# A change to a kernel

A Trainium2 kernel in raw Bass. Each change is traced through the code before it is run; then its result is given, and at the end why.

## The inputs

From the reference program:

~~~python
D_MODEL = 1024
BATCH = 1
SEQ = 256
DEPTH = 2
HEAD_DIM = 64
ROPE_THETA = 10000.0
NORM_EPS = 1e-6
Q_BLOCK = 128
D_FF = 2816
A_HEADS = 4
IDX_HEADS = 4
IDX_DIM = 64
DSA_TOPK_MAX = 256
B_HEADS = 4
MOBA_BLOCK = 256
MOBA_TOPK = 3
C_HEADS = 8
C_GROUPS = 2
C_REP = C_HEADS // C_GROUPS
CMP_BLOCK = 32
CMP_STRIDE = 16
CMP_HIDDEN = 128
SLC_BLOCK = 64
SLC_TOPN = 16
WINDOW = 512
FORCE_SCORE = 1e30
N_BRANCH = 3
A_WIDTH = A_HEADS * HEAD_DIM
B_WIDTH = B_HEADS * HEAD_DIM
C_WIDTH = C_HEADS * HEAD_DIM
IN_SIZES = (A_WIDTH, 2 * HEAD_DIM, IDX_HEADS * IDX_DIM, IDX_DIM, IDX_HEADS, 3 * B_WIDTH, C_WIDTH, 6 * C_GROUPS * HEAD_DIM, 3 * C_HEADS, N_BRANCH * D_MODEL)
IN_COLS = sum(IN_SIZES)
kernel_name = 'hybrid_dsa_moba_nsa_macaron'
_drawn_inputs = setup_inputs
def setup_inputs(seed: int = 0) -> dict:
    key = jax.random.key(seed)
    k = jax.random.split(key, 22)
    L, D = DEPTH, D_MODEL
    def nrm(kk, shape, fan_in):
        return jax.random.normal(kk, shape, jnp.float32) * (fan_in ** -0.5)
    def gain(kk, shape):
        return 1.0 + 0.05 * jax.random.normal(kk, shape, jnp.float32)
    cmp_in = CMP_BLOCK * HEAD_DIM
    return {
        'x': jax.random.normal(k[0], (BATCH, SEQ, D), jnp.float32),
        'ffn1_norm': gain(k[1], (L, D)),
        'ffn1_w_gate': nrm(k[2], (L, D, D_FF), D),
        'ffn1_w_up': nrm(k[3], (L, D, D_FF), D),
        'ffn1_w_down': nrm(k[4], (L, D_FF, D), D_FF),
        'mix_norm': gain(k[5], (L, D)),
        'w_in': nrm(k[6], (L, D, IN_COLS), D),
        'cmp_pos_k': 0.1 * jax.random.normal(k[7], (L, CMP_BLOCK, HEAD_DIM), jnp.float32),
        'cmp_w1_k': nrm(k[8], (L, cmp_in, CMP_HIDDEN), cmp_in),
        'cmp_w2_k': nrm(k[9], (L, CMP_HIDDEN, HEAD_DIM), CMP_HIDDEN),
        'cmp_pos_v': 0.1 * jax.random.normal(k[10], (L, CMP_BLOCK, HEAD_DIM), jnp.float32),
        'cmp_w1_v': nrm(k[11], (L, cmp_in, CMP_HIDDEN), cmp_in),
        'cmp_w2_v': nrm(k[12], (L, CMP_HIDDEN, HEAD_DIM), CMP_HIDDEN),
        'w_branch_a': nrm(k[13], (L, A_WIDTH, D), A_WIDTH),
        'w_branch_b': nrm(k[14], (L, B_WIDTH, D), B_WIDTH),
        'w_branch_c': nrm(k[15], (L, C_WIDTH, D), C_WIDTH),
        'w_out': nrm(k[16], (L, D, D), D),
        'ffn2_norm': gain(k[17], (L, D)),
        'ffn2_w_gate': nrm(k[18], (L, D, D_FF), D),
        'ffn2_w_up': nrm(k[19], (L, D, D_FF), D),
        'ffn2_w_down': nrm(k[20], (L, D_FF, D), D_FF),
        'final_norm': gain(k[21], (D,)),
    }
def setup_inputs(seed=0):
    import zlib
    import numpy as np
    out = dict(_drawn_inputs(seed))
    spreads = {}
    factors = {'cmp_pos_k': 8.0}
    for name, (base, spread) in spreads.items():
        noise = np.random.default_rng([zlib.crc32(name.encode()), seed]).standard_normal(out[name].shape)
        drawn = base * np.exp(spread * noise) if base else spread * noise
        out[name] = jnp.asarray(drawn.astype(out[name].dtype))
    for name, factor in factors.items():
        out[name] = (out[name] * factor).astype(out[name].dtype)
    return out
~~~

## The kernel

This version passes the check below. Parts that the changes do not touch are left out, as marked.

~~~python
from contextlib import ExitStack
import numpy as np
import concourse.bass as bass
from concourse import mybir
F32 = mybir.dt.float32
F32R = mybir.dt.float32r
BF16 = mybir.dt.bfloat16
ALU = mybir.AluOpType
ACT = mybir.ActivationFunctionType
AX_X = mybir.AxisListType.X
ds = bass.ds
P = 128
SEQ, D, DFF, DEPTH = 256, 1024, 2816, 2
NT = SEQ // P
KD = D // P
HD = 64
EPS = 1e-6
ATT_SCALE = HD ** -0.5
IDX_SCALE = (4 * HD) ** -0.5
TOPK = SEQ // 4
NCMP, CMP_STRIDE, CMP_BLOCK = 15, 16, 32
CPAD = 16
BIG = 1e30
FILL = -3.0e38
TAKEN = -3.4e38
A_Q, A_K, A_V, I_Q, I_K, I_W = 0, 256, 320, 384, 640, 704
B_Q, B_K, B_V, C_Q = 708, 964, 1220, 1476
C_KC, C_VC, C_KS, C_VS, C_KW, C_VW, C_G, M_G = 1988, 2116, 2244, 2372, 2500, 2628, 2756, 2780
NPROJ = M_G
LASTU = NPROJ - 5 * 512
SLAB = 2048
FSTEP = 256
NSTEP = DFF // FSTEP
FFN_SLABS = 3 * NSTEP
MIX_SLABS = 33
LAYER_SLABS = 2 * FFN_SLABS + MIX_SLABS
M_CK, M_CV = 13, 14
S_CK, S_CV = FFN_SLABS + M_CK, FFN_SLABS + M_CV
LAYER_SPLITS = LAYER_SLABS - 2
M_BR, M_WO = 25, 29
QBLK = {"A": 0, "I": 2, "B": 4, "R": 6}
KBLK = {"A": 0, "I": 1, "B": 2, "S": 4, "W": 6}
NQB, NKB, NRB = 10, 8, 18
ROPE = {
# ... lines 45 to 51 left out
FILLS = [((0, 1), ("qs", 0), ("qs", 1)), ((2, 3), ("k", 0), ("q", 2)), ((4, 5), ("q", 3), ("k", 1)),
# ... lines 53 to 55 left out
NFILL = len(FILLS) + 2
T1 = 5
PAIRS = ["I", "C", "B", "S0", "S1", "W0", "W1", "A"]
NPOS = len(PAIRS) + 2
V_STEPS = 184
SETUP_WARM, SETUP_G = 1, 17
def build(nc, x_in, ffn1_w_gate, ffn1_w_up, ffn1_w_down, w_in, cmp_w1_k, cmp_w2_k, cmp_w1_v, cmp_w2_v,
# ... lines 63 to 65 left out
    with ctx:
        def sb(name, shape, dt=F32):
            return ctx.enter_context(nc.sbuf_tensor(name, shape, dt))
        def sem(name):
            return ctx.enter_context(nc.semaphore(name))
# ... lines 71 to 74 left out
        ht_hi = sb("ht_hi", [P, KD, SEQ], F32R)
        ht_lo = sb("ht_lo", [P, KD, SEQ], F32R)
# ... lines 77 to 83 left out
        gr = sb("gates", [P, NT * 3 * D])
# ... lines 85 to 128 left out
        ps = ctx.enter_context(nc.psum_tensor("ps", [P, 8, 512], F32))
# ... lines 130 to 167 left out
        gate_t = sem("gate_t")
# ... lines 169 to 174 left out
        ot_ps = sem("ot_ps")
        ot_h = sem("ot_h")
        y_ps = sem("y_ps")
# ... lines 178 to 180 left out
        def of(s):
            return s if isinstance(s, tuple) else (0, s)
        def slot(s):
            return of(s)[1] % 3
        def wait_raw(eng, l, s):
            i, c = of(s)
            eng.wait_ge(raw_in[c % 3], l * (32 * LAYER_SLABS // 3) + i * 32 + 32 * (c // 3 + 1))
        def wait_used(eng, l, s):
            i, c = of(s)
            eng.wait_ge(slab_used, l * LAYER_SLABS + i * 3 + (c + 1 + 3))
        def splits(c):
            return c - (c > S_CK) - (c > S_CV)
        def wait_hi(eng, l, s):
            i, c = of(s)
            eng.wait_ge(hi_done, l * LAYER_SPLITS + i * 3 + splits(c) + 1)
        def wait_lo(eng, l, s):
            i, c = of(s)
            eng.wait_ge(lo_done, l * LAYER_SPLITS + i * 3 + splits(c) + 1 + 3)
        def apart(eng):
            eng.sem_inc(waited, 1)
        def wait_step(eng, l, name):
            eng.wait_ge(v_step, l * V_STEPS + at_step[name])
        def score_views(t):
            if t == 0:
                return ps[:, 4, :].rearrange("p (h c) -> p h c", h=4)
            return ps[:, 2:4, :].rearrange("p b (h c) -> p (b h) c", h=2)
        def prob_view(b, t):
            a, w = (0, P) if t == 0 else (512, SEQ)
            return prob[:, b, a:a + 4 * w].rearrange("p (h c) -> p h c", h=4)
        def heads_of(pair):
            if pair == "A":
                return QBLK["A"], KBLK["A"], 0, lambda h: A_V, A_Q
            if pair == "I":
                return QBLK["I"], KBLK["I"], 0, None, None
            if pair == "B":
                return QBLK["B"], KBLK["B"], 1, lambda h: B_V + h * HD, B_Q
            g = int(pair[1])
            v = C_VS if pair[0] == "S" else C_VW
            return QBLK["R"] + 2 * g, KBLK[pair[0]] + g, 0, lambda h: v + g * HD, C_Q + g * 4 * HD
        PT_FILLS = [(0, 0), (1, 0), (1, 1)]
        def fills_before(e):
            return 0 if e <= 1 else 1 + 3 * (e - 2)
        PT_LAYER = fills_before(len(PAIRS))
        def act_parts(i):
            if isinstance(i, int) and i == NSTEP - 1:
                return [h[:, KD - 2:KD, :].rearrange("p j c -> p (j c)") for h in (ht_hi, ht_lo)]
            return [h[:, :, :].rearrange("p j c -> p (j c)") for h in (at_hi, at_lo)]
        PT_ACT = 1 + 2 * (len(PAIRS) - 2)
        def acts_before(e):
            return 0 if e <= 1 else 1 + 2 * (e - 2)
        def copy_fill(copy, f):
            bank = 4 + f % 4
            if f >= len(FILLS):
                v = f - len(FILLS)
                src = ps[:, bank, :].rearrange("p (g c) -> p g c", g=2)
                copy(kvs[0:64, v, :, :], src[0:64], 1.0)
                copy(kvs[64:P, v, :, 0:SEQ - 1], src[64:P, :, 1:SEQ], 1.0)
                return
            (k0, b0), (k1, b1) = FILLS[f][1:]
            if k0 == "n":
                copy(qn_t[:, b0:b0 + 2, :].rearrange("p b c -> p (b c)"), ps[:, bank, :], ATT_SCALE)
                return
            if k0 == k1 != "k":
                copy(q_t[:, b0:b0 + 2, :].rearrange("p b c -> p (b c)"), ps[:, bank, :], ATT_SCALE if k0 == "qs" else 1.0)
                return
            for j, (kind, b) in enumerate(FILLS[f][1:]):
                src = ps[:, bank, j * SEQ:(j + 1) * SEQ]
                if kind == "k":
                    copy(k_t[0:64, b, 0, :], src[0:64], 1.0)
# ... lines 250 to 252 left out
        def table_loads():
            for n, w in enumerate((cmp_w2_k, cmp_w2_k, cmp_w2_v)):
                yield w2_all[:, :, n, :], w.rearrange("l p d -> p l d")
            yield cos_s[:, :, :], cos_t.rearrange("(t p) c -> p t c", p=P)
            yield sin_s[:, :, :], sin_t.rearrange("(t p) c -> p t c", p=P)
        TABLE_DMAS = 5
        block = ctx.enter_context(nc.Block())
        @block.vector
        def _(dve):
            count = [0]
            def step(ins, name=None):
                count[0] += 1
                ins.then_inc(v_step, 1)
                if name is not None:
                    at_step[name] = count[0]
            def own(l):
                dve.wait_ge(v_step, l * V_STEPS + count[0])
            def convert(l, s, w=SLAB):
                wait_raw(dve, l, s)
                wait_hi(dve, l, s)
                i, c = of(s)
                wait_used(dve, l, (i, c - 3))
                n = slot(s)
                nc.vector.tensor_tensor(wlo[:, n, 0:w], raw[:, n, 0:w], whi[:, n, 0:w].bitcast(F32),
                                        ALU.subtract).then_inc(lo_done, 1)
            def prep(l, n, banks, blocks=range(4)):
                for k in [2 * b + j for b in blocks for j in range(2)]:
                    if k % 2 == 0:
                        dve.wait_ge(hth, (l * 3 + n) * KD + k + 2)
                    src = ps[:, banks[(k // 2) % 2], (k % 2) * SEQ:(k % 2 + 1) * SEQ]
                    nc.vector.scalar_tensor_tensor(ht_lo[:, k, :], src, gains[:, n * KD + k:n * KD + k + 1],
                                                   ht_hi[:, k, :].bitcast(F32), ALU.mult,
                                                   ALU.subtract).then_inc(htl, 1)
            def residual(l, n, bank0, factor, last_slab, banks=None):
                for g in range(4):
                    if g == 2 and banks:
# ... lines 289 to 300 left out
            def products(l, f, i):
                r = l * 2 + f
                for t in range(NT):
                    dve.wait_ge(silu_done, r * (2 * NSTEP) + i * 2 + t + 1)
                    if not (isinstance(i, int) and i == 0):
                        dve.wait_ge(at_ps, r * NSTEP + i)
                    bank = t + (6 if isinstance(i, int) and i == 0 else 0)
                    nc.vector.scalar_tensor_tensor(act[:, t, :], ps[:, bank, FSTEP:2 * FSTEP], rstd[:, t:t + 1],
                                                   sg[:, t, :], ALU.mult, ALU.mult).then_inc(act_done, 1)
            def act_rest(l, f, i):
                dve.wait_ge(ath, (l * 2 + f) * NSTEP + i + 1)
                hi, lo = act_parts(i)
                nc.vector.tensor_tensor(lo, ps[:, 2, :], hi.bitcast(F32), ALU.subtract).then_inc(atl, 1)
            def ffn(l, f):
                n, s0 = 2 * f, f * (FFN_SLABS + MIX_SLABS)
# ... lines 316 to 326 left out
                def one(i):
                    r, c = (0, 3 * i) if isinstance(i, int) else (i, 0)
                    convert(l, (r, s0 + c + 1))
                    convert(l, (r, s0 + c + 2))
                    products(l, f, i)
                    convert(l, (r, s0 + c + 3))
                    act_rest(l, f, i)
# ... lines 334 to 362 left out
            def fill_out(l, f):
                dve.wait_ge(fill_ps, l * NFILL + f + 1)
                copy_fill(lambda o, i, k: step(nc.vector.tensor_scalar(o, i, k, None, ALU.mult)), f)
                at_step["fill", f] = count[0]
            def cmp_windows(l):
                dve.wait_ge(fill_a, l * 7 + 7)
                dve.wait_ge(mix_ready, l * 2 + 2)
                own(l)
                for v in range(2):
                    for g in range(2):
                        for a in range(2):
                            win = kvs[:, v, g, 16 * a:16 * a + CMP_STRIDE * NCMP]\
                                .rearrange("p (n j r) -> p j n r", j=8, r=2)[:, :, :, 0]
                            o = cmpm[:, v, 8 * a:8 * a + 8, g * CPAD:g * CPAD + NCMP]
                            pb = pos_c[:, v, 8 * a:8 * a + 8].unsqueeze(2).broadcast_to([P, 8, NCMP])
                            step(nc.vector.tensor_tensor(o, win, pb, ALU.add), ("windows",))
# ... lines 379 to 396 left out
            def compressed_out(l):
                dve.wait_ge(cmp_ps, l * 2 + 2)
                src = ps[:, 7, 64:96].rearrange("p (g c) -> p g c", g=2)
                step(nc.vector.tensor_copy(kc_t[0:64, :, 0, :], src[0:64]))
                step(nc.vector.tensor_copy(kc_t[64:P, :, 1, :], src[64:P]), ("kc",))
                vb = ps[:, 7, 96:160].unsqueeze(1).broadcast_to([P, 8, HD])
                step(nc.vector.tensor_tensor(v_blk[:, :, :], vb, hsel[:, :].unsqueeze(2).broadcast_to([P, 8, HD]),
                                             ALU.mult), ("v_blk",))
            def maxima(l, e):
                pair, b = PAIRS[e], e % 2
                own(l)
                for t in range(NT):
                    dve.wait_ge(sc_ps, l * 16 + 2 * e + t + 1)
                    if pair == "C":
                        continue
                    step(nc.vector.tensor_reduce(nmax[:, b, 4 * t:4 * t + 4], score_views(t), AX_X, ALU.max,
                                                 negate=True), ("max", e))
                if pair == "C":
                    sc = ps[:, 4, 0:256].rearrange("p (h c) -> p h c", h=16)
                    step(nc.vector.tensor_reduce(nmax[:, b, :], sc, AX_X, ALU.max, negate=True))
                    own(l)
                    o = prob[:, b, 0:256].rearrange("p (h c) -> p h c", h=16)
                    step(nc.vector.tensor_tensor(o, sc, nmax[:, b, :].unsqueeze(2).broadcast_to([P, 16, CPAD]),
                                                 ALU.add), ("max", e))
# ... lines 421 to 460 left out
            def index_scores(l):
                dve.wait_ge(exp_done, l * len(PAIRS) + 1)
                for t in range(NT):
                    wv = work[:, 0:P] if t == 0 else work[:, P:3 * P]
                    for h in range(4):
                        own(l)
                        step(nc.vector.scalar_tensor_tensor(
                            wv, prob_view(0, t)[:, h, :], pr[:, t, I_W + h:I_W + h + 1],
                            cmask[:, t, 0:(t + 1) * P] if h == 0 else wv, ALU.mult, ALU.add), ("index",))
# ... lines 470 to 479 left out
                    own(l)
                    step(nc.vector.tensor_scalar(sel_b[:, :], work[:, :], TAKEN, -BIG, ALU.not_equal, ALU.mult),
                         ("selected",))
            def branch_out(l, br, order, pieces=range(4)):
                for g in pieces:
                    half, t = g // 2, g % 2
                    if g < 3:
                        dve.wait_ge(y_ps, l * 9 + order * 3 + g + 1)
                    else:
                        wait_used(dve, l, FFN_SLABS + (M_BR, M_BR + 2, M_BR + 3)[order])
                    dve.wait_ge(gate_ready, l * 12 + 4 * br + 2 * half + t + 1)
                    gv = gate[:, t, br, half * 512:(half + 1) * 512]
                    bank = g + (4 if order == 1 else 0)
                    step(nc.vector.tensor_tensor(gv, ps[:, bank, :], gv, ALU.mult), ("gated", br, g))
                    if order == 2:
                        own(l)
                        dve.wait_ge(zsum, l * 4 + g + 1)
                        step(nc.vector.tensor_tensor(gv, gv, gate[:, t, 1, half * 512:(half + 1) * 512],
                                                     ALU.add), ("z", g))
            def turned_rest(l, n):
                k, bank = 2 * (n % 4), 4 + n % 4
                dve.wait_ge(ot_h, l * 8 + n + 1)
                step(nc.vector.tensor_tensor(ht_lo[:, k:k + 2, :].rearrange("p k c -> p (k c)"), ps[:, bank, :],
                                             ht_hi[:, k:k + 2, :].rearrange("p k c -> p (k c)").bitcast(F32),
                                             ALU.subtract), ("turned", n))
            def mixer(l):
                S = FFN_SLABS
# ... lines 507 to 521 left out
                convert(l, S + 15)
                compress(l)
                convert(l, S + 16)
                rounds = [0, 1, 3, 2, 3, 3, 4, 0, 0, 0]
                done = 0
                for e in range(NPOS):
                    if 1 <= e - 2:
                        normed(l, e - 2)
                    if 2 <= e - 1 < len(PAIRS):
                        dve.wait_ge(pt_ps, l * PT_LAYER + fills_before(e - 1) + 2)
                        dve.wait_ge(o_ps, l * 7 + e - 2)
                        step(nc.vector.tensor_copy(p_t[:, 1, :], ps[:, 6, :]), ("pt", e - 1))
                    if e == 1:
                        compressed_out(l)
                    if 0 < e < len(PAIRS):
                        maxima(l, e)
                    if e == 1:
                        index_scores(l)
                    convert(l, S + 17 + e)
                    for _ in range(rounds[e]):
                        select_round(l, done)
                        done += 1
                assert done == 16
                for n in range(4):
                    turned_rest(l, n)
                convert(l, S + 27)
                branch_out(l, 1, 0)
                convert(l, S + 28)
                convert(l, S + 29)
                branch_out(l, 2, 1)
                branch_out(l, 0, 2, range(0, 3))
                turned_rest(l, 4)
                branch_out(l, 0, 2, range(3, 4))
                turned_rest(l, 5)
                convert(l, S + 30)
                for n in range(6, 8):
                    turned_rest(l, n)
                for m in range(31, 34):
                    convert(l, S + m)
                residual(l, 1, 0, 1.0, S + 32, (4, 5))
            dve.sem_inc(lo_done, 3)
            nc.vector.memset(k_t[:, :, :, :], 0.0).then_inc(setup_v, 1)
            dve.wait_ge(setup_pe, 1)
            nc.vector.tensor_copy(cols[:, :], ps[:, 0, 0:112]).then_inc(setup_v, 1)
            dve.wait_ge(setup_g, SETUP_G)
            convert(0, 0)
# ... lines 568 to 579 left out
        def _(pool):
            n = [0]
            def step(ins):
                n[0] += 1
                ins.then_inc(setup_g, 1)
            def own():
                pool.wait_ge(setup_g, n[0])
# ... lines 587 to 618 left out
            def layer_gains(l):
                nc.gpsimd.tensor_copy(gains.rearrange("p (n k) -> p n k", n=3),
                                      cols[:, 0:48].rearrange("p (n c) -> p n c", n=3)[:, :, ds(l * KD, KD)])\
                    .then_inc(cur_ready, 1)
            def mixer_constants(l):
                pool.wait_ge(tables_in, TABLE_DMAS * 16)
                nc.gpsimd.tensor_copy(pos_c, cols[:, 48:112].rearrange("p (v c) -> p v c", v=2)[:, :, ds(l * 16, 16)])\
                    .then_inc(mix_ready, 1)
                nc.gpsimd.tensor_copy(cur[:, 3 * KD + 32:].unsqueeze(1),
                                      w2_all[:, ds(l, 1), :, :].rearrange("p a b c -> p a (b c)"))\
                    .then_inc(mix_ready, 1)
            def norm(p):
                pool.wait_ge(ssq_done, p * NT + NT)
                apart(pool)
                nc.gpsimd.tensor_scalar(msq[:, :], ssq[:, :], 1.0 / D, EPS, ALU.mult, ALU.add).then_inc(rstd_ready, 1)
                pool.wait_ge(rstd_ready, p * 3 + 1)
                nc.gpsimd.tensor_tensor(rstd[:, :], msq[:, :], mhalf[:, :], ALU.pow).then_inc(rstd_ready, 1)
                pool.wait_ge(rstd_ready, p * 3 + 2)
                apart(pool)
                nc.gpsimd.tensor_scalar(hrstd[:, :], rstd[:, :], 0.5, None, ALU.mult).then_inc(rstd_ready, 1)
            with pool.Fori(0, DEPTH) as l:
                pool.wait_ge(htl, l * 3 * KD)
                layer_gains(l)
                norm(l * 3)
                mixer_constants(l)
                norm(l * 3 + 1)
                for w in range(6):
                    for t in range(NT):
                        pool.wait_ge(gate_t, l * 12 + 2 * w + t + 1)
                        apart(pool)
                        gv = gate[:, t, w // 2, (w % 2) * 512:(w % 2 + 1) * 512]
                        nc.gpsimd.tensor_scalar(gv, gv, 0.5, 0.5, ALU.mult, ALU.add).then_inc(gate_ready, 1)
                for g in range(4):
                    half, t = g // 2, g % 2
                    wait_step(pool, l, ("gated", 2, g))
                    a, b = (gate[:, t, br, half * 512:(half + 1) * 512] for br in (1, 2))
                    nc.gpsimd.tensor_tensor(a, a, b, ALU.add).then_inc(zsum, 1)
# ... lines 656 to 658 left out
            apart(pool)
            nc.gpsimd.tensor_scalar(msq[:, :], last_ms[:, 0:2], EPS, None, ALU.add).then_inc(rstd_ready, 1)
            for t in range(NT):
                pool.wait_ge(ssq_done, p * NT + 3 + t)
# ... lines 663 to 669 left out
        def _(eng):
# ... lines 671 to 675 left out
            def convert(l, s, w=SLAB):
                wait_raw(eng, l, s)
                i, c = of(s)
                wait_used(eng, l, (i, c - 3))
                n = slot(s)
                nc.scalar.activation(whi[:, n, 0:w], raw[:, n, 0:w], ACT.Copy).then_inc(hi_done, 1)
            def squares(p):
                for t in range(NT):
                    nc.scalar.activation(p_t[:, t, :].bitcast(BF16), x[:, t, :], ACT.Square,
                                         accum_out=ssq[:, t:t + 1]).then_inc(ssq_done, 1)
            def prep(l, n, banks, blocks=range(4)):
                for k in [2 * b + j for b in blocks for j in range(2)]:
                    eng.wait_ge(xt_ps, (l * 3 + n) * 4 + k // 2 + 1)
                    src = ps[:, banks[(k // 2) % 2], (k % 2) * SEQ:(k % 2 + 1) * SEQ]
                    nc.scalar.activation(ht_hi[:, k, :], src, ACT.Copy,
                                         scale=gains[:, n * KD + k:n * KD + k + 1]).then_inc(hth, 1)
                if 3 in blocks:
                    squares(l * 3 + n)
            def silu(l, f, i, first):
                r, s0 = l * 2 + f, f * (FFN_SLABS + MIX_SLABS)
                wait_used(eng, l, s0 + 1 if first else s0 + 3 * i if isinstance(i, int) else (i, s0))
                for t in range(NT):
                    if not first:
                        eng.wait_ge(act_done, r * (2 * NSTEP) + i * 2 + t - 1)
                    nc.scalar.activation(sg[:, t, :], ps[:, t + (6 if first else 0), 0:FSTEP], ACT.Silu,
                                         scale=rstd[:, t:t + 1]).then_inc(silu_done, 1)
            def act_round(l, f, i):
                eng.wait_ge(at_ps, (l * 2 + f) * NSTEP + i + 1)
                nc.scalar.activation(act_parts(i)[0], ps[:, 2, :], ACT.Copy).then_inc(ath, 1)
# ... lines 705 to 721 left out
                def one(i):
                    r, c = (0, 3 * i) if isinstance(i, int) else (i, 0)
                    convert(l, (r, s0 + c + 1))
                    convert(l, (r, s0 + c + 2))
                    silu(l, f, i, False)
                    convert(l, (r, s0 + c + 3))
                    act_round(l, f, i)
# ... lines 729 to 733 left out
            def project_out(l, u):
                w = 512 if u < 5 else LASTU
                wait_used(eng, l, FFN_SLABS + (2 * u + 1 if u < 5 else 10))
                for t in range(NT):
                    nc.scalar.activation(pr[:, t, u * 512:u * 512 + w], ps[:, 2 * (u % 2) + t, 0:w], ACT.Copy,
                                         scale=rstd[:, t:t + 1]).then_inc(proj_done, 1)
            def gates(l, w):
                wait_used(eng, l, FFN_SLABS + (12 if w == 0 else 16 + 2 * (w - 1)))
                for t in range(NT):
                    nc.scalar.activation(gate[:, t, w // 2, (w % 2) * 512:(w % 2 + 1) * 512], ps[:, t, :], ACT.Tanh,
                                         scale=hrstd[:, t:t + 1]).then_inc(gate_t, 1)
            def exps(l, e):
                pair, b = PAIRS[e], e % 2
                if pair == "I":
                    for t in range(NT):
                        eng.wait_ge(sc_ps, l * 16 + 2 * e + t + 1)
                        ins = nc.scalar.activation(prob_view(b, t), score_views(t), ACT.Relu, scale=IDX_SCALE)
                    ins.then_inc(exp_done, 1)
                    return
                wait_step(eng, l, ("max", e))
                if pair == "C":
                    pv = prob[:, b, 0:256]
                    nc.scalar.activation(pv, pv, ACT.Exp).then_inc(exp_done, 1)
                    return
                if e == 2:
                    wait_step(eng, l, ("index",))
                for t in range(NT):
                    for h in range(4):
                        ins = nc.scalar.activation(prob_view(b, t)[:, h, :], score_views(t)[:, h, :], ACT.Exp,
                                                   bias=nmax[:, b, 4 * t + h:4 * t + h + 1],
                                                   accum_out=den[:, b, 4 * t + h:4 * t + h + 1])
                ins.then_inc(exp_done, 1)
            def prob_out(l, e, f):
                eng.wait_ge(pt_ps, l * PT_LAYER + fills_before(e) + f + 1)
                if e > 1:
                    eng.wait_ge(o_ps, l * 7 + e - 1)
                w = 256 if PAIRS[e] == "C" else 512
                nc.scalar.activation(p_t[:, f, 0:w], ps[:, 5, 0:w], ACT.Copy).then_inc(pt_a, 1)
            def turned(l, n):
                k, bank = 2 * (n % 4), 4 + n % 4
                eng.wait_ge(ot_ps, l * 8 + n + 1)
                nc.scalar.activation(ht_hi[:, k:k + 2, :].rearrange("p k c -> p (k c)"), ps[:, bank, :],
                                     ACT.Copy).then_inc(ot_h, 1)
            def mixer(l):
                S = FFN_SLABS
# ... lines 779 to 788 left out
                for f in range(0, NFILL, 2):
                    eng.wait_ge(fill_ps, l * NFILL + f + 1)
                    copy_fill(lambda o, i, k: copied.append(nc.scalar.activation(o, i, ACT.Copy, scale=k)), f)
                    copied.pop().then_inc(fill_a, 1)
                    copied.clear()
                gates(l, 0)
                convert(l, S + 15)
                wait_step(eng, l, ("gelu arg",))
                nc.scalar.activation(hid3[:, :], hid2[:, :], ACT.Tanh, scale=0.7978845608028654).then_inc(gelu_t, 1)
                convert(l, S + 16)
                for e in range(NPOS):
                    if e in (2, 4, 6, 8):
                        gates(l, e // 2)
                    if 1 <= e - 1 < len(PAIRS):
                        prob_out(l, e - 1, 0)
                    convert(l, S + 17 + e)
                    if 2 <= e - 1 < len(PAIRS):
                        prob_out(l, e - 1, 2)
                    if e < len(PAIRS):
                        exps(l, e)
                gates(l, 5)
                for n in range(4):
                    turned(l, n)
                for m in range(27, 30):
                    convert(l, S + m)
                for n in range(4, 6):
                    turned(l, n)
                convert(l, S + 30)
                for n in range(6, 8):
                    turned(l, n)
                for m in range(31, 35):
                    convert(l, S + m)
            def warm_up():
                nc.scalar.activation(warm[:, :], mhalf[:, 0:1], ACT.Copy).then_inc(warmed, 1)
            copied = []
            eng.wait_ge(setup_g, SETUP_WARM)
# ... lines 825 to 839 left out
        def _(pe):
            def three(o, xh, xl, wh, wl, start, stop):
                nc.tensor.matmul(o, xh, wh, start=start, stop=False)
                nc.tensor.matmul(o, xh, wl, start=False, stop=False)
                return nc.tensor.matmul(o, xl, wh, start=False, stop=stop)
            def ready(l, s):
                wait_hi(pe, l, s)
                wait_lo(pe, l, s)
            def prep(l, n, banks, blocks=range(4)):
                for b in blocks:
                    pe.wait_ge(x_new, (l * 3 + n) * 4 + 2 * (b // 2) + 2)
                    if b >= 2:
                        pe.wait_ge(htl, (l * 3 + n) * KD + 2 * (b - 1))
                    for j in range(2):
                        for t in range(NT):
                            ins = nc.tensor.transpose(ps[:, banks[b % 2], j * SEQ + t * P:j * SEQ + (t + 1) * P],
                                                      x[:, t, (2 * b + j) * P:(2 * b + j + 1) * P], ident[:, :])
                    ins.then_inc(xt_ps, 1)
            def wide(l, s, k0, nk, banks, width, kstart, kstop, first=False, n=0, halfway=None):
                ready(l, s)
                wv = whi[:, slot(s), 0:nk * width].rearrange("p (k c) -> p k c", k=nk)
                wr = wlo[:, slot(s), 0:nk * width].rearrange("p (k c) -> p k c", k=nk)
                for kk in range(nk):
                    k = k0 + kk
                    if halfway and kk == nk // 2:
                        halfway()
                    if first:
                        pe.wait_ge(htl, (l * 3 + n) * KD + k + 1)
                    for t in range(NT):
                        ins = three(ps[:, banks[t], 0:width], ht_hi[:, k, t * P:(t + 1) * P],
                                    ht_lo[:, k, t * P:(t + 1) * P], wv[:, kk, :], wr[:, kk, :],
                                    k == kstart, k == kstop)
                ins.then_inc(slab_used, 1)
            def tall(l, s, hi, lo, k0, bank0, start, stop, signal=None, between={}):
                ready(l, s)
                wv = whi[:, slot(s), :].rearrange("p (j c) -> p j c", j=2)
                wr = wlo[:, slot(s), :].rearrange("p (j c) -> p j c", j=2)
                for g in range(4):
                    half, t = g // 2, g % 2
                    if g in between:
                        between[g]()
                    for j in range(2):
                        ins = three(ps[:, bank0 + g, :], hi[:, k0 + j, t * P:(t + 1) * P],
                                    lo[:, k0 + j, t * P:(t + 1) * P], wv[:, j, half * 512:(half + 1) * 512],
                                    wr[:, j, half * 512:(half + 1) * 512], start and j == 0, stop and j == 1)
                    if g == 3:
                        ins.then_inc(slab_used, 1)
                    elif signal is not None:
                        ins.then_inc(signal, 1)
            def gate_up(l, f, i, first=False, halfway=None):
                r, s0 = l * 2 + f, f * (FFN_SLABS + MIX_SLABS)
                if not first:
                    pe.wait_ge(act_done, r * (2 * NSTEP) + i * 2)
                for a in range(2):
                    s = s0 + a if first else s0 + 3 * i - 1 + a if isinstance(i, int) else (i, s0 - 1 + a)
                    wide(l, s, 4 * a, 4, (6, 7) if first else (0, 1), 512, 0, KD - 1, first, 2 * f,
                         halfway if a == 0 else None)
            def turn(l, f, i):
                r = l * 2 + f
                pe.wait_ge(act_done, r * (2 * NSTEP) + i * 2 + 2)
                for j in range(2):
                    for t in range(NT):
                        ins = nc.tensor.transpose(ps[:, 2, j * SEQ + t * P:j * SEQ + (t + 1) * P],
                                                  act[:, t, j * P:(j + 1) * P], ident[:, :])
                ins.then_inc(at_ps, 1)
            def down(l, f, i, s, start=False, between={}):
                pe.wait_ge(atl, (l * 2 + f) * NSTEP + i + 1)
                if isinstance(i, int) and i == NSTEP - 1:
                    tall(l, s, ht_hi, ht_lo, KD - 2, 4, False, True, sub_out, between)
                else:
                    tall(l, s, at_hi, at_lo, 0, 4, start, False, None, between)
# ... lines 911 to 953 left out
            def compress(l, v):
                s = FFN_SLABS + M_CK + v
                wait_raw(pe, l, s)
                w1 = raw[:, slot(s), :].rearrange("p (j c) -> p j c", j=16)
                for j in range(16):
                    ins = nc.tensor.matmul(ps[:, 7, 32 * v:32 * v + 32], w1[:, j, :], cmpm[:, v, j, :],
                                           start=j == 0, stop=j == 15)
                ins.then_inc(slab_used, 1)
            def scores(l, e):
                pair = PAIRS[e]
                if e:
                    pe.wait_ge(exp_done, l * len(PAIRS) + e)
                qb, kb, kstep, _, _ = heads_of(pair) if pair != "C" else (0,) * 5
                if pair == "A":
# ... lines 968 to 1000 left out
            def turn_probs(l, e, f):
                pair, b = PAIRS[e], e % 2
                if f == 0:
                    pe.wait_ge(exp_done, l * len(PAIRS) + e + 1)
                if pair == "C":
                    for t in range(NT):
                        ins = nc.tensor.transpose(ps[:, 5, t * P:(t + 1) * P], prob[:, b, t * P:(t + 1) * P],
                                                  ident[:, :])
                    ins.then_inc(pt_ps, 1)
                    return
                if f == 1 and PAIRS[e - 1] == "C":
                    wait_step(pe, l, ("norm", e - 1))
                if f == 2:
                    pe.wait_ge(pt_a, l * PT_ACT + acts_before(e) + 1)
                t, kt = PT_FILLS[f]
                for h in range(4):
                    ins = nc.tensor.transpose(ps[:, 6 if f == 1 else 5, h * P:(h + 1) * P],
                                              prob_view(b, t)[:, h, kt * P:(kt + 1) * P], ident[:, :])
                ins.then_inc(pt_ps, 1)
            def weighted(l, e):
                pair = PAIRS[e]
                pe.wait_ge(pt_a, l * PT_ACT + acts_before(e + 1))
                if e > 1:
                    wait_step(pe, l, ("pt", e))
                    wait_step(pe, l, ("norm", e - 1))
                if pair == "C":
                    for t in range(NT):
                        ins = nc.tensor.matmul(ps[:, 7 - t, :], p_t[:, 0, t * P:(t + 1) * P],
                                               v_blk[:, :, :].rearrange("p h c -> p (h c)"), start=True, stop=True)
                    ins.then_inc(o_ps, 1)
                    return
                vcol = heads_of(pair)[3]
                for t in range(NT):
                    for h in range(4):
                        for f, (ft, kt) in enumerate(PT_FILLS):
                            if ft != t:
                                continue
                            ins = nc.tensor.matmul(ps[:, 7, (t * 4 + h) * HD:(t * 4 + h + 1) * HD],
                                                   p_t[:, f, h * P:(h + 1) * P],
                                                   pr[:, kt, vcol(h):vcol(h) + HD], start=kt == 0, stop=kt == t,
                                                   skip_group_check=True)
                ins.then_inc(o_ps, 1)
            def turn_out(l, n):
                for j in range(2):
                    for t in range(NT):
                        k = 2 * (n % 4) + j
                        if n < 4:
                            c0 = (B_Q + k * P) if k < 2 else (C_Q + (k - 2) * P) if k < 6 else (A_Q + (k - 6) * P)
                            src = pr[:, t, c0:c0 + P]
                        else:
                            src = gate[:, t, 0, k * P:(k + 1) * P]
                        ins = nc.tensor.transpose(ps[:, 4 + n % 4, j * SEQ + t * P:j * SEQ + (t + 1) * P], src,
                                                  ident[:, :])
                ins.then_inc(ot_ps, 1)
            def mixer(l):
                S = FFN_SLABS
                for u in range(5):
# ... lines 1058 to 1060 left out
                    for a in range(2):
                        wide(l, S + 2 * u + a, 4 * a, 4, banks, 512, 0, KD - 1, u == 0, 1,
                             (lambda: prep(l, 1, (2, 3), [2, 3])) if u == a == 0 else None)
                pe.wait_ge(proj_done, l * 12 + 8)
                wide(l, S + 10, 0, KD, (2, 3), LASTU, 0, KD - 1)
                wait_step(pe, l, ("rope", 3))
                for f in range(T1):
                    if f == 0:
                        pe.wait_ge(proj_done, l * 12 + 10)
                    fill(l, f)
                wide(l, S + 11, 0, 4, (0, 1), 512, 0, KD - 1)
                pe.wait_ge(proj_done, l * 12 + 12)
                wait_step(pe, l, ("rope", 5))
                for f in range(T1, NFILL):
                    fill(l, f)
                wide(l, S + 12, 4, 4, (0, 1), 512, 0, KD - 1)
                wait_step(pe, l, ("windows",))
                compress(l, 0)
                compress(l, 1)
                def compressed():
                    wait_step(pe, l, ("hidden",))
                    nc.tensor.matmul(ps[:, 7, 64:96], w2k, hid[:, 0:32], start=True, stop=True).then_inc(cmp_ps, 1)
                    nc.tensor.matmul(ps[:, 7, 96:160], hid_v[:, :, :].rearrange("p h c -> p (h c)"), w2v, start=True,
                                     stop=True).then_inc(cmp_ps, 1)
                wait_step(pe, l, ("fill", 9))
                pe.wait_ge(fill_a, l * 7 + 7)
                for e in range(NPOS):
                    if e == 1:
                        wait_step(pe, l, ("v_blk",))
                    if 1 <= e - 1 < len(PAIRS):
                        turn_probs(l, e - 1, 0)
                        if e - 1 > 2:
                            turn_probs(l, e - 1, 1)
                    if e < len(PAIRS):
                        scores(l, e)
                    if e - 1 == 2:
                        turn_probs(l, e - 1, 1)
                    if 2 <= e - 1 < len(PAIRS):
                        turn_probs(l, e - 1, 2)
                    if e % 2 == 0:
                        pe.wait_ge(gate_t, l * 12 + e + 2)
                    wide(l, S + 15 + e, 4 * (e % 2), 4, (0, 1), 512, 0, KD - 1)
                    if e == 0:
                        compressed()
                    if 1 <= e - 1 < len(PAIRS):
                        weighted(l, e - 1)
                wait_step(pe, l, ("norm", len(PAIRS) - 1))
                for n in range(4):
                    turn_out(l, n)
                pe.wait_ge(gate_t, l * 12 + 12)
                wait_step(pe, l, ("turned", 0))
                tall(l, S + 25, ht_hi, ht_lo, 0, 0, True, True, y_ps)
                wait_step(pe, l, ("turned", 3))
                tall(l, S + 26, ht_hi, ht_lo, 2, 4, True, False)
                tall(l, S + 27, ht_hi, ht_lo, 4, 4, False, True, y_ps)
                wait_step(pe, l, ("gated", 1, 3))
                def turn_z(n):
                    wait_step(pe, l, ("z", 1 if n < 6 else 3))
                    turn_out(l, n)
                tall(l, S + 28, ht_hi, ht_lo, 6, 0, True, True, y_ps, {3: lambda: turn_z(4)})
                turn_z(5)
                wait_step(pe, l, ("gated", 0, 3))
                for a in range(4):
                    if a == 1:
                        turn_z(6)
                        turn_z(7)
                    wait_step(pe, l, ("turned", 4 + a))
                    if a < 3:
                        tall(l, S + 29 + a, ht_hi, ht_lo, 2 * a, 0, a == 0, False)
                    else:
                        tall(l, S + 32, ht_hi, ht_lo, 6, 0, False, True, sub_out,
                             {3: lambda: prep(l, 2, (4, 5), [0])})
                prep(l, 2, (4, 5), [1])
            pe.sem_inc(slab_used, 3)
            pe.wait_ge(rows_in, 16)
            pe.wait_ge(setup_g, 5)
            nc.tensor.transpose(ps[:, 0, 0:112], rows[:, :], ident[0:112, 0:112]).then_inc(setup_pe, 1)
            with pe.Fori(0, DEPTH) as l:
                ffn(l, 0)
                mixer(l)
                ffn(l, 1)
        @block.sync
        def _(sp):
            def load(l, s, parts):
                i, c = of(s)
                before = c - 3
                if before in (S_CK, S_CV):
                    wait_used(sp, l, before)
                else:
                    b = splits(before) if before >= 0 else before
                    sp.wait_ge(lo_done, l * LAYER_SPLITS + i * 3 + b + 1 + 3)
                for dst, src in parts:
                    sp.dma_start(dst, src).then_inc(raw_in[slot(s)], 16)
            def rows_cols(w, l, r0, nk, c0, n):
                v = w[ds(l, 1), ds(r0, nk * P), ds(c0, n)]
                return v.rearrange("a (k p) c -> p (a k) c", p=P)
            def slab(s, nk):
                return lambda w: raw[:, slot(s), 0:nk * w].rearrange("p (k c) -> p k c", k=nk)
            def load_gate_up(l, s, wg, wu, a, col):
                v = slab(s, 4)(512)
                load(l, s, [(v[:, :, 0:FSTEP], rows_cols(wg, l, 512 * a, 4, col, FSTEP)),
                            (v[:, :, FSTEP:], rows_cols(wu, l, 512 * a, 4, col, FSTEP))])
            def load_halves(l, s, w, r0, nk, c0, n):
                v = slab(s, nk)(n)
                h = nk // 2
                load(l, s, [(v[:, 0:h, :], rows_cols(w, l, r0, h, c0, n)),
                            (v[:, h:nk, :], rows_cols(w, l, r0 + h * P, h, c0, n))])
            def ffn(l, f, wg, wu, wd):
                s0 = f * (FFN_SLABS + MIX_SLABS)
                for a in range(2):
                    load_gate_up(l, s0 + a, wg, wu, a, 0)
                with sp.Fori(1, NSTEP) as i:
                    for a in range(2):
                        load_gate_up(l, (i, s0 - 1 + a), wg, wu, a, i * FSTEP)
                    load_halves(l, (i, s0 + 1), wd, i * FSTEP - FSTEP, 2, 0, D)
                load_halves(l, s0 + FFN_SLABS - 1, wd, DFF - FSTEP, 2, 0, D)
            def mixer(l):
                S = FFN_SLABS
# ... lines 1179 to 1206 left out
_INS = ["x", "ffn1_w_gate", "ffn1_w_up", "ffn1_w_down", "w_in", "cmp_w1_k", "cmp_w2_k", "cmp_w1_v", "cmp_w2_v",
        "w_branch_a", "w_branch_b", "w_branch_c", "w_out", "ffn2_w_gate", "ffn2_w_up", "ffn2_w_down", "final_norm"]
_ROWS = ["ffn1_norm", "mix_norm", "ffn2_norm", "cmp_pos_k", "cmp_pos_v"]
def rope_tables():
    half = HD // 2
    inv = np.float32(10000.0) ** (-np.arange(half, dtype=np.float32) / np.float32(half))
    ang = np.arange(SEQ, dtype=np.float32)[:, None] * inv[None, :].astype(np.float32)
    c, s = np.cos(ang).astype(np.float32), np.sin(ang).astype(np.float32)
    return np.concatenate([c, c], 1), np.concatenate([-s, s], 1)
def kernel(**inputs):
# ... lines 1217 to 1223 left out
    for name, a in given:
        arrays[f"in_{name}_dram"] = a
        args.append(nc.dram_tensor(f"in_{name}_dram", a.shape, mybir.dt.from_np(a.dtype), kind="ExternalInput").ap())
    args.append(nc.dram_tensor("out_0_dram", (1, SEQ, D), F32, kind="ExternalOutput").ap())
# ... lines 1228 to 1231 left out
~~~

## The check

Each version is built for the chip and then run in the instruction-level simulator with its race detector on. The run must end, and the outputs must be finite and agree with the reference within bounds. A version can fail by a data race, a semaphore race, a deadlock, NaN or inf, wrong values, a read of memory that it has not written, or a refusal by the build. The simulator fills memory that was never written with NaN and refuses most reads of bytes that still belong to an earlier tile. The race detector takes semaphore waits and drains, with what follows from them, as order. Queue order serves between TensorE's matmuls and transposes, except in the row-tile case below; on another engine it does not order a compute instruction's write after an earlier compute instruction's read, whatever the distance. It also counts as data races, when nothing orders them, two engines on one PSUM bank and 32-partition quadrant, reads included; two matmuls from different row tiles of one tiling mode into one bank and quadrant; and two Pool instructions in which different Q7 cores both read or both write the same 16 partitions, the cores being counted from each operand's start partition. A wait on an engine's compute instruction covers its earlier compute instructions. Most reads of SBUF or PSUM bytes last written under another tensor's name are refused, padding included.

## Change 1, to the kernel above

~~~diff
--- before.py
+++ after.py
@@ -221,6 +221,8 @@
         def fills_before(e):
             return 0 if e <= 1 else 1 + 3 * (e - 2)
         PT_LAYER = fills_before(len(PAIRS))
+        def y_bank(g):
+            return (g + 2) % 4
         def act_parts(i):
             if isinstance(i, int) and i == NSTEP - 1:
                 return [h[:, KD - 2:KD, :].rearrange("p j c -> p (j c)") for h in (ht_hi, ht_lo)]
@@ -489,7 +491,7 @@
                         wait_used(dve, l, FFN_SLABS + (M_BR, M_BR + 2, M_BR + 3)[order])
                     dve.wait_ge(gate_ready, l * 12 + 4 * br + 2 * half + t + 1)
                     gv = gate[:, t, br, half * 512:(half + 1) * 512]
-                    bank = g + (4 if order == 1 else 0)
+                    bank = (y_bank(g), 4 + g, g)[order]
                     step(nc.vector.tensor_tensor(gv, ps[:, bank, :], gv, ALU.mult), ("gated", br, g))
                     if order == 2:
                         own(l)
@@ -531,7 +533,7 @@
                         dve.wait_ge(pt_ps, l * PT_LAYER + fills_before(e - 1) + 2)
                         dve.wait_ge(o_ps, l * 7 + e - 2)
                         step(nc.vector.tensor_copy(p_t[:, 1, :], ps[:, 6, :]), ("pt", e - 1))
-                    if e == 1:
+                    if e == 0:
                         compressed_out(l)
                     if 0 < e < len(PAIRS):
                         maxima(l, e)
@@ -547,12 +549,13 @@
                 convert(l, S + 27)
                 branch_out(l, 1, 0)
                 convert(l, S + 28)
+                branch_out(l, 2, 1, range(0, 2))
                 convert(l, S + 29)
-                branch_out(l, 2, 1)
+                branch_out(l, 2, 1, range(2, 4))
                 branch_out(l, 0, 2, range(0, 3))
                 turned_rest(l, 4)
+                turned_rest(l, 5)
                 branch_out(l, 0, 2, range(3, 4))
-                turned_rest(l, 5)
                 convert(l, S + 30)
                 for n in range(6, 8):
                     turned_rest(l, n)
@@ -806,9 +809,11 @@
                         prob_out(l, e - 1, 2)
                     if e < len(PAIRS):
                         exps(l, e)
+                turned(l, 0)
+                turned(l, 1)
                 gates(l, 5)
-                for n in range(4):
-                    turned(l, n)
+                turned(l, 2)
+                turned(l, 3)
                 for m in range(27, 30):
                     convert(l, S + m)
                 for n in range(4, 6):
@@ -870,7 +875,7 @@
                                     ht_lo[:, k, t * P:(t + 1) * P], wv[:, kk, :], wr[:, kk, :],
                                     k == kstart, k == kstop)
                 ins.then_inc(slab_used, 1)
-            def tall(l, s, hi, lo, k0, bank0, start, stop, signal=None, between={}):
+            def tall(l, s, hi, lo, k0, bank0, start, stop, signal=None, between={}, bank_of=lambda g: g):
                 ready(l, s)
                 wv = whi[:, slot(s), :].rearrange("p (j c) -> p j c", j=2)
                 wr = wlo[:, slot(s), :].rearrange("p (j c) -> p j c", j=2)
@@ -879,7 +884,7 @@
                     if g in between:
                         between[g]()
                     for j in range(2):
-                        ins = three(ps[:, bank0 + g, :], hi[:, k0 + j, t * P:(t + 1) * P],
+                        ins = three(ps[:, bank0 + bank_of(g), :], hi[:, k0 + j, t * P:(t + 1) * P],
                                     lo[:, k0 + j, t * P:(t + 1) * P], wv[:, j, half * 512:(half + 1) * 512],
                                     wr[:, j, half * 512:(half + 1) * 512], start and j == 0, stop and j == 1)
                     if g == 3:
@@ -1082,6 +1087,10 @@
                     nc.tensor.matmul(ps[:, 7, 64:96], w2k, hid[:, 0:32], start=True, stop=True).then_inc(cmp_ps, 1)
                     nc.tensor.matmul(ps[:, 7, 96:160], hid_v[:, :, :].rearrange("p h c -> p (h c)"), w2v, start=True,
                                      stop=True).then_inc(cmp_ps, 1)
+                def outputs_turned():
+                    wait_step(pe, l, ("norm", len(PAIRS) - 1))
+                    turn_out(l, 0)
+                    turn_out(l, 1)
                 wait_step(pe, l, ("fill", 9))
                 pe.wait_ge(fill_a, l * 7 + 7)
                 for e in range(NPOS):
@@ -1099,34 +1108,35 @@
                         turn_probs(l, e - 1, 2)
                     if e % 2 == 0:
                         pe.wait_ge(gate_t, l * 12 + e + 2)
-                    wide(l, S + 15 + e, 4 * (e % 2), 4, (0, 1), 512, 0, KD - 1)
                     if e == 0:
                         compressed()
+                    wide(l, S + 15 + e, 4 * (e % 2), 4, (0, 1), 512, 0, KD - 1,
+                         halfway=outputs_turned if e == NPOS - 1 else None)
                     if 1 <= e - 1 < len(PAIRS):
                         weighted(l, e - 1)
-                wait_step(pe, l, ("norm", len(PAIRS) - 1))
-                for n in range(4):
-                    turn_out(l, n)
-                pe.wait_ge(gate_t, l * 12 + 12)
+                turn_out(l, 2)
+                turn_out(l, 3)
                 wait_step(pe, l, ("turned", 0))
-                tall(l, S + 25, ht_hi, ht_lo, 0, 0, True, True, y_ps)
+                tall(l, S + 25, ht_hi, ht_lo, 0, 0, True, True, y_ps,
+                     {2: lambda: pe.wait_ge(gate_t, l * 12 + 12)}, bank_of=y_bank)
                 wait_step(pe, l, ("turned", 3))
                 tall(l, S + 26, ht_hi, ht_lo, 2, 4, True, False)
                 tall(l, S + 27, ht_hi, ht_lo, 4, 4, False, True, y_ps)
                 wait_step(pe, l, ("gated", 1, 3))
-                def turn_z(n):
-                    wait_step(pe, l, ("z", 1 if n < 6 else 3))
-                    turn_out(l, n)
-                tall(l, S + 28, ht_hi, ht_lo, 6, 0, True, True, y_ps, {3: lambda: turn_z(4)})
-                turn_z(5)
-                wait_step(pe, l, ("gated", 0, 3))
+                def turn_z(*banks):
+                    for n in banks:
+                        wait_step(pe, l, ("z", 1 if n < 6 else 3))
+                        turn_out(l, n)
+                tall(l, S + 28, ht_hi, ht_lo, 6, 0, True, True, y_ps, {3: lambda: turn_z(4, 5)})
                 for a in range(4):
                     if a == 1:
-                        turn_z(6)
-                        turn_z(7)
+                        turn_z(6, 7)
                     wait_step(pe, l, ("turned", 4 + a))
-                    if a < 3:
-                        tall(l, S + 29 + a, ht_hi, ht_lo, 2 * a, 0, a == 0, False)
+                    if a == 0:
+                        tall(l, S + 29, ht_hi, ht_lo, 0, 0, True, False, None,
+                             {3: lambda: wait_step(pe, l, ("gated", 0, 3))})
+                    elif a < 3:
+                        tall(l, S + 29 + a, ht_hi, ht_lo, 2 * a, 0, False, False)
                     else:
                         tall(l, S + 32, ht_hi, ht_lo, 6, 0, False, True, sub_out,
                              {3: lambda: prep(l, 2, (4, 5), [0])})
~~~

### Trace

1. Hunks in order.
 - (a) `y_bank(g)`: g 0,1,2,3 gives 2,3,0,1.
 - (b) `branch_out`: order 0 reads bank `y_bank(g)`; orders 1 and 2 keep 4+g and g.
 - (c) Vector: `compressed_out` moves from e=1 to e=0 (bank 7, `kc_t`, `v_blk`, `cmp_ps`).
 - (d) Vector: `branch_out(l, 2, 1)` is split around `convert(l, S + 29)`; `turned_rest(l, 5)` moves ahead of piece 3 of the last branch.
 - (e) Scalar: `turned(l, 0)` and `turned(l, 1)` move ahead of `gates(l, 5)`.
 - (f) `tall` gains `bank_of`, default identity.
 - (g) PE: `compressed()` moves before the e=0 `wide`; `turn_out` 0 and 1 run halfway through the e=9 `wide`; the wait on `gate_t` moves to g=2 of slab S+25.
 - (h) PE: `turn_z(4, 5)` runs inside slab S+28; the wait on ("gated",0,3) moves to g=3 of slab S+29.

2. Counts. Do moved steps break `V_STEPS = 184` or a name's index? Every `step` call survives once, so the total per layer stays. `at_step` is filled as the vector block is traced, before the PE block, so "turned",5, ("gated",0,3) and ("z",3) take their new positions. Between `compressed_out`'s old and new places stand only `convert` (no `v_step`) and zero selection rounds (`rounds[0]` is 0); "kc" and "v_blk" keep their numbers.

3. (c) and `compressed()`: is there a cycle? Vector at e=0 waits `cmp_ps >= l*2+2`. PE reaches `compressed()` after scores(l,0), `gate_t >= l*12+2` and "hidden". `gates(l, 0)` precedes all this on Scalar. "hidden" is presumably set by the vector's `compress(l)`, whose body is left out; that call stands before the loop in either version. The vector's `convert(l, S + 17)` now follows `compressed_out`, but the PE needs slab S+17 only at `wide` e=2. The e=0 `wide` needs S+15, converted earlier. The load of S+17 waits on the use of S+14, which is PE's `compress(l, 1)`. No cycle is visible; scores is partly left out, but it stood before `compressed()` already.

4. Bank 7 around that move. The two matmuls write columns 64:160. Earlier users are fills 3, 7 and 11 on Vector (PE waits ("windows",)) and the compression product (PE waits "hidden"). The slab S+15 matmuls use banks 0 and 1, and scores for "I" use 4, 2 and 3. The next bank-7 writer is `weighted(l, 1)` at e=2, after `wait_step(pe, l, ("v_blk",))` at e=1. `kc_t` and `v_blk` are overwritten after `cmp_ps`, which follows the previous layer's PE reads in issue order; MATMULs complete in program order by the Trainium skill's TensorE page. That closes the WAR.

5. (g) Halfway at e=9: `wide(l, S + 24, 4, 4, (0, 1), ...)` runs kk 0,1 (k=4,5), then at kk=2 waits ("norm",7). Can that wait be met? The vector's `normed(l, 7)` is the first item of its e=9 trip and needs `weighted(l, 7)`, issued by PE at e=8. The vector's e=8 `convert(l, S + 25)` needs use of S+22 (PE e=7). So it is met. Slab S+24 itself was converted at e=7.

6. What do transposes 0 and 1 overwrite? Bank 4: scores t=0 of pair A, read by maxima and exps; PE waited `exp_done >= l*8+8` in `turn_probs(l, 7, 0)`. Bank 5: transposed probabilities, read by Scalar `prob_out`; `weighted(l, 7)` waited `pt_a`. The open accumulation lies in banks 0 and 1, so a clear of written bits in banks 4 and 5 does not touch it.

7. Does `turned` overwrite operands that the second half of slab S+24 still reads? `turned(l, 0)` writes `ht_hi[:, 0:2]` and `turned(l, 1)` writes 2:4; the remaining trips read k=6,7 only. Slab S+23 read 0..3 at e=8, before `turn_out(l, 0)`, so `ot_ps >= l*8+1` covers it. `turned_rest` writes `ht_lo` at the same k. `turned(l, 2)`, writing 4:6, needs `ot_ps >= l*8+3`, incremented only after the whole `wide`. Disjoint or ordered in every case.

8. (e) Could Scalar stall before `gates(l, 5)` while PE needs it? PE needs `gate_t >= l*12+12` only at g=2 of slab S+25. Turns 0 and 1 need only step 5's events. `gates(l, 5)` waits use of S+24, which PE issues without Scalar's further help. The e=8 wait is `l*12+10`, that is gates 4. No deadlock.

9. Slab S+25 by g:
 - g=0: bank 2, g=1: bank 3. Both last held scores t=1, covered by `exp_done`.
 - g=2: bank 0, g=3: bank 1. Both follow the moved `gate_t` wait, so Scalar's Tanh reads are over.
 - Operands k=0,1 wait ("turned",0).
 - Vector order 0 reads 2,3,0 on `y_ps` l*9+1..3, and bank 1 on `wait_used` of S+25. The banks match the PE's.

10. Slabs S+26 and S+27 use banks 4..7 after ("turned",3), the last vector read there. `branch_out(l, 2, 1, range(0, 2))` waits `y_ps` l*9+4 and l*9+5, signalled by S+27, whose conversion precedes. Slab S+28 is converted before that first half, so PE is not starved. `convert(l, S + 29)` needs use of S+26 only. Pool's `zsum` follows ("gated",2,g), and its `gate_ready` for w=5 follows gates 5.

11. Slab S+28 writes banks 0..3 after ("gated",1,3), so all order-0 reads are done. At g=3, `turn_z(4, 5)` waits ("z",1): the vector needs `y_ps` l*9+7 and l*9+8, signalled at g=0 and 1. Transpose 5 reads gate columns 256:512, which are half 0, complete with z 0 and z 1. It overwrites bank 5, whose order-1 vector read precedes z 1. Scalar `turned(l, 5)` follows its converts 27..29, the last needing use of S+26. The vector's `turned_rest(l, 5)` before piece 3 needs only transpose 5, now issued before g=3.

12. Slab S+29 without the up-front ("gated",0,3): may PE overwrite banks 0..2 too early? It waits ("turned",4), which the vector counts after gated 0,0 to 0,2. Bank 3 waits ("gated",0,3) at g=3. The vector reaches that through use of S+28, already issued. Transposes 6 and 7 wait ("z",3); their destination banks 6 and 7 were last read by order 1. `turned` 6 and 7 overwrite k=4..7 after `ot_ps`, behind slabs S+27 and S+28.

13. Builder matters: `bank_of` is passed by keyword; `outputs_turned` is defined before the loop; `y_bank` lives in the enclosing scope. No new operand kind or memory appears.

14. Weighing: the riskiest new access is slab S+29 overwriting banks 0..2 before ("gated",0,3), closed by `wait_step(pe, l, ("turned", 4 + a))`, which the vector counts after ("gated",0,2). The halfway transposes are closed by disjoint k and by ("norm",7). No fault was found in the printed lines; the forecast is that it passes.

Verdict before the run: it passes the check (chance of passing: 91 in 100).

### Result

The version passed the check.

## Why change 1 passed

A near version failed with a data race:

~~~text
RaceCondition: Single-core race (core 0)
WRITE(ht_hi) without proper synchronization with prior op READ(ht_hi) which is PE instruction #1752, but this WRITE is only synchronized with PE instructions through #1750.
Prior Instruction I-4342 :  PE Matmult out=[dt.float32@ps_set:[[4096, 128], [1, 512]]] in=[dt.float32r@wlo_set+1024:[[6144, 128], [1, 512]], dt.float32r@ht_hi_set+1536:[[2048, 128], [1, 128]]] start_tensor_calc=False stop_tensor_calc=False tile_size=(128, 128) tile_position=(0, 0) 
[cut]
~~~

From that version to this one:

~~~diff
--- before.py
+++ after.py
@@ -810,7 +810,9 @@
                     if e < len(PAIRS):
                         exps(l, e)
-                for n in range(4):
-                    turned(l, n)
+                turned(l, 0)
+                turned(l, 1)
                 gates(l, 5)
+                turned(l, 2)
+                turned(l, 3)
                 for m in range(27, 30):
                     convert(l, S + m)
@@ -1088,6 +1090,6 @@
                 def outputs_turned():
                     wait_step(pe, l, ("norm", len(PAIRS) - 1))
-                    for n in range(4):
-                        turn_out(l, n)
+                    turn_out(l, 0)
+                    turn_out(l, 1)
                 wait_step(pe, l, ("fill", 9))
                 pe.wait_ge(fill_a, l * 7 + 7)
@@ -1113,4 +1115,6 @@
                     if 1 <= e - 1 < len(PAIRS):
                         weighted(l, e - 1)
+                turn_out(l, 2)
+                turn_out(l, 3)
                 wait_step(pe, l, ("turned", 0))
                 tall(l, S + 25, ht_hi, ht_lo, 0, 0, True, True, y_ps,
~~~

The easiest place to break is `ht_hi` during the last `wide` (e=9, slab S+24, k 4 to 7). Its `halfway` call runs at kk=2, so the matmuls still to come read k=6 and 7. `turned(l, n)` writes k = 2n and 2n+1: turns 0 and 1 touch 0 to 3, turn 2 touches 4 and 5 (already read), turn 3 touches 6 and 7.

The near version issued all four `turn_out` calls halfway, and Scalar ran all four turns before `gates(l, 5)`. Its message names a READ at `ht_hi_set+1536`; 1536/256 gives k=6, and `wlo_set+1024` is kk=2 of slot 0. The WRITE is likely `turned(l, 3)`, whose wait on `ot_ps` covers PE only up to the transposes (#1750), not matmul #1752.

Here `turn_out(l, 2)` and `turn_out(l, 3)` follow the `wide`, so `eng.wait_ge(ot_ps, l * 8 + n + 1)` for n=3 covers every read. `turned(l, 2)` and `turned(l, 3)` also stand after `gates(l, 5)`, whose `wait_used` waits for slab S+24: a second guard, which stood before all four turns in the starting kernel. The deciding rule, in the message and the check, is that a write must be synchronized with earlier reads on another engine. Either guard alone is not run.

On a chip. No chip run of this version is shown, and a pass in the simulator leaves that open.

The trace in hindsight. Step 7 decided it: the later trips "read k=6,7 only", and later `ot_ps` increments come "only after the whole `wide`". It named `turned(l, 2)`, not `turned(l, 3)`, the write that lands on k=6 and 7; its reason covers both. Step 8 noted that `gates(l, 5)` waits for S+24 but did not use this as the second guard. Step 3 rested on left-out bodies ("presumably"); the pass settles for the simulator that no deadlock arises there.

To carry over. When transposes and the copies that follow them are moved into the middle of a matmul loop, list which operand blocks the remaining trips still read, and check that each copy's semaphore value is incremented after the last read of the block it overwrites.
